# A change to a kernel

A Trainium2 kernel in raw Bass. Each change is traced through the code before it is run; then its result is given, and at the end why.

## The inputs

From the reference program:

~~~python
D_MODEL = 1024
BATCH = 1
SEQ = 512
DEPTH = 2
A_HEADS = 4
A_DK = 64
A_DV = 64
B_HEADS = 8
B_GROUPS = 2
B_HPG = B_HEADS // B_GROUPS
B_DH = 64
C_HEADS = 4
C_DH = 64
MIX_WIDTH = A_HEADS * A_DV + B_HEADS * B_DH + C_HEADS * C_DH
D_FF = 4 * D_MODEL
ROPE_THETA = 500000.0
ROT_DIM = B_DH // 4
EPS = 1e-6
NEG_BIG = -1e30
POS_BIG = 1e30
TINY = 1e-30
HGRN_CHUNK = 64
CMP_BLOCK = 32
CMP_STRIDE = 16
CMP_HIDDEN = 128
SEL_BLOCK = 64
SEL_TOPK = 16
WINDOW = 512
NSA_QBLOCK = 64
FOX_QBLOCK = 128
IN_SPLIT = (
    A_HEADS * A_DK, A_HEADS * A_DK, A_HEADS * A_DV, A_HEADS * A_DV,
    B_HEADS * B_DH,
    B_GROUPS * B_DH, B_GROUPS * B_DH,
    B_GROUPS * B_DH, B_GROUPS * B_DH,
    B_GROUPS * B_DH, B_GROUPS * B_DH,
    3 * B_HEADS,
    C_HEADS * C_DH, C_HEADS * C_DH, C_HEADS * C_DH, C_HEADS,
)
IN_WIDTH = sum(IN_SPLIT)
GRID_W = 64
Q_BLOCK = 128
A_HEAD_DIM = 64
A_ROT = A_HEAD_DIM // 4
A_Q = A_HEADS * 2 * A_HEAD_DIM
A_K = A_HEADS * 2 * A_HEAD_DIM
B_NOPE = 64
def setup_inputs(seed=0):
    out = dict(first_inputs(seed))
    for name, value in second_inputs(seed + 1).items():
        if name != "x":
            out[name + "_2"] = value
    return out
def setup_inputs(seed=0):
    import zlib
    import numpy as np
    out = dict(_drawn_inputs(seed))
    spreads = {}
    factors = {'hgrn_lb_logits': 2.873,
     'hgrn_onorm_g': 4.092,
     'nsa_qn_g': 8.0,
     'nsa_kn_g': 8.0,
     'nsa_cmp_pos': 5.445,
     'fox_qn_g': 5.579,
     'fox_kn_g': 6.067,
     'fox_fb': 27.41,
     'even_lam_q1_2': 7.242,
     'even_lam_k1_2': 8.0,
     'even_lam_q2_2': 8.0,
     'even_lam_k2_2': 6.391,
     'even_subln_g_2': 33.202,
     'even_q_norm_g_2': 8.0,
     'even_w_uq_2': 2.927,
     'even_kv_norm_g_2': 8.0,
     'odd_rel_bias_2': 43.86,
     'b_router_group_2': 6.918,
     'b_router_expert_2': 20.98}
    for name, (base, spread) in spreads.items():
        noise = np.random.default_rng([zlib.crc32(name.encode()), seed]).standard_normal(out[name].shape)
        drawn = base * np.exp(spread * noise) if base else spread * noise
        out[name] = jnp.asarray(drawn.astype(out[name].dtype))
    for name, factor in factors.items():
        out[name] = (out[name] * factor).astype(out[name].dtype)
    return out
~~~

## The kernel

This version passes the check below. Parts that the changes do not touch are left out, as marked.

~~~python
import math
from contextlib import ExitStack
import concourse.bass as bass
from concourse import mybir
F32 = mybir.dt.float32
F32R = mybir.dt.float32r
U32 = mybir.dt.uint32
ALU = mybir.AluOpType
ACT = mybir.ActivationFunctionType
AX = mybir.AxisListType
ADD, SUB, MUL, MAX, MIN = ALU.add, ALU.subtract, ALU.mult, ALU.max, ALU.min
NEG = -1e30
TINY = 1e-30
S, D = 512, 1024
# ... lines 15 to 19 left out
ALPHA = 4 ** 0.25
# ... lines 21 to 26 left out
NCONST = _o
# ... lines 28 to 58 left out
    tok = 2 * (128 * np.arange(4)[None, :, None] + p[:, None, None]) + np.arange(2)[None, None, :]
# ... lines 60 to 87 left out
    reciprocal = tensor_copy = memset = bn_stats = bn_aggr = max = max_index = tensor_single_scalar = _none
# ... lines 89 to 91 left out
        self.S, self.real, self.e, self.seen = S, real, Null(), {}
# ... lines 93 to 95 left out
    def wait_ge(self, name, *key):
        sig = self.S[name]
        if self.counting:
            return
        value = sig.at[key]
        if self.seen.get(name, 0) < value:
            self.seen[name] = value
            self.real.wait_ge(sig.h, value)
# ... lines 104 to 110 left out
    def then(self, name, inst, *key):
        key = key or ("step", self.S[name].n)
        inst.then_inc(*self.S[name](*key))
        self.wait_ge(name, *key)
# ... lines 115 to 121 left out
def bc(ap, axis, n):
    a = ap.unsqueeze(axis)
    sh = list(a.shape)
    sh[axis] = n
    return a.broadcast_to(sh)
# ... lines 127 to 131 left out
def mm(e, out, pairs, start=True, stop=True, skip=False):
# ... lines 133 to 136 left out
class Kern:
    def __init__(self, nc, ctx, A, out, scr):
        self.nc, self.A, self.out, self.xd, self.yd, self.tab = nc, A, out, scr["xd"], scr["yd"], scr["tab"]
        self.total = 52900
# ... lines 141 to 145 left out
        self.bank = [ctx.enter_context(nc.psum_tensor(f"ps{i}", [128, 512], F32)) for i in range(8)]
        self.osem = {n: ctx.enter_context(nc.semaphore("over_" + n)) for n in
                     ("idx", "w", "row", "gath", "turn", "xt", "up", "sig", "v", "down", "y", "out")}
        self.S = Sigs(nc, ctx)
        self.pe, self.dve, self.act = Eng(self.S, nc.tensor), Eng(self.S, nc.vector), Eng(self.S, nc.scalar)
        self.pool, self.sp = Eng(self.S, nc.gpsimd), Eng(self.S, nc.sync)
        self.top = self.pieces = 0
        self.layout()
    def m(self, off, n, parts=128, p0=0):
# ... lines 155 to 161 stand in the diff
        return self.rounded[off, n][:, :]
    def halves(self, off):
        return [self.r(off + 2048 * i, 2048).rearrange("p (k n) -> p k n", k=4) for i in range(2)]
    def block(self, off):
        hs = self.halves(off)
        return lambda kk: hs[kk // 4][:, kk % 4, :]
# ... lines 168 to 172 left out
    def layout(self):
        self.X = self.m(self.alloc(4096), 4096).rearrange("p (t n) -> p t n", t=4)
        self.HTo = self.alloc(4096)
        self.HT = self.m(self.HTo, 4096).rearrange("p (k n) -> p k n", k=8)
        self.slots = [self.alloc(4096) for _ in range(3)]
        self.spare = self.alloc(4096)
# ... lines 179 to 182 left out
        self.ident = const("ident")
# ... lines 184 to 196 left out
        A = self.A
        pairs = [(self.m(co, NCONST), A["c_main"])]
# ... lines 199 to 224 left out
        self.chunks, self.where, self.before, self.freed = weight_chunks(self.A), {}, {}, {}
# ... lines 226 to 252 left out
        sp = self.sp
# ... lines 254 to 273 left out
def dram_chunk(src, k, cols, parts=128):
    c0, n = cols
# ... lines 276 to 331 left out
        self.K, self.S, self.name, self.prev = K, K.S, name, prev.name if prev else None
# ... lines 333 to 348 left out
        K = self.K
# ... lines 350 to 358 left out
        K, S = self.K, self.S
# ... lines 360 to 369 left out
        K = self.K
# ... lines 371 to 376 left out
        K, S = self.K, self.S
# ... lines 378 to 398 left out
class Turn(Stage):
    def __init__(self, K, name, prev, lo, src=None, gain=None, scratch=0):
        self.lo, self.src, self.gain, self.scratch = lo, src, gain, scratch
        super().__init__(K, name, prev)
    def setup(self):
        K = self.K
# ... lines 405 to 416 left out
        K, S = self.K, self.S
# ... lines 418 to 432 left out
        K, S = self.K, self.S
# ... lines 434 to 453 left out
        def high(u):
            act.wait_ge("nx_gain", self.name, u)
            act.e.activation(self.place(self.hr, u), self.gained(u), ACT.Copy).then_inc(*S["nx_hi"](self.name, u))
# ... lines 457 to 462 left out
    def dve(self, dve):
        K, S = self.K, self.S
# ... lines 465 to 481 left out
        v.reciprocal(self.ss, self.ss).then_inc(*S["nx_norm"](self.name, "rec"))
# ... lines 483 to 489 left out
        def low(u):
            dve.wait_ge("nx_hi", self.name, u)
            v.tensor_tensor(self.place(self.lr, u), self.gained(u), self.place(self.hr, u).bitcast(F32),
                            SUB).then_inc(*S["nx_lo"](self.name, u))
# ... lines 494 to 498 left out
class Job:
    def __init__(self, mode, n, chunk, hi, lo, group, first=True, last=True, acts=None, dves=None):
        self.mode, self.n, self.chunk, self.hi, self.lo = mode, n, chunk, hi, lo
        self.group, self.first, self.last, self.acts, self.dves = group, first, last, acts, dves
class Dense(Stage):
    DEPTH = 4
    BANKS = ("dn_ev_a", "dn_ev_v")
    def __init__(self, K, name, prev, jobs, entered=None):
        self.jobs, self.entered = jobs, entered or (prev.name if prev else None)
        super().__init__(K, name, prev)
    def setup(self):
        K = self.K
# ... lines 511 to 513 left out
        for i, (job, kk) in enumerate(self.plan):
            if kk == 7:
                K.frees(job.chunk, "dn_lo", self.p0 + i)
    def piece(self, i):
        K = self.K
        job, kk = self.plan[i]
# ... lines 520 to 522 left out
    def acc(self, job, j):
        return self.K.bank[4 * (job.group % 2) + j]
    def pe(self, pe):
        S = self.S
        pe.wait_end(self.entered)
        for i, (job, kk) in enumerate(self.plan):
            pe.wait_ge("dn_lo", self.p0 + i)
            if kk == 0 and job.first and job.group >= 2:
                for j in range(4):
                    pe.wait_any(self.BANKS, self.name, job.group - 2, j)
            _, wh, wl = self.piece(i)
            self.ready(pe, job, kk)
            xh, xl = job.hi(kk), job.lo(kk)
# ... lines 536 to 542 stand in the diff
            r.then_inc(*S["dn_mm"](self.p0 + i))
            self.pe_beside(pe, i)
    def act(self, act):
        for i in range(3):
            self.high(act, i)
        act.wait_end(self.entered)
        for i, (job, kk) in enumerate(self.plan):
# ... lines 550 to 556 left out
    def high(self, act, i):
        job, kk = self.plan[i]
        w, wh, _ = self.piece(i)
        self.K.wait_weights(act, job.chunk)
        if self.p0 + i >= 4:
            act.wait_ge("dn_mm", self.p0 + i - 4)
        act.e.activation(wh, w, ACT.Copy).then_inc(*self.S["dn_hi"](self.p0 + i))
# ... lines 564 to 567 left out
        for i, (job, kk) in enumerate(self.plan):
# ... lines 569 to 575 left out
    def low(self, dve, i):
        w, wh, wl = self.piece(i)
        dve.wait_ge("dn_hi", self.p0 + i)
        dve.e.tensor_tensor(wl, w, wh.bitcast(F32), SUB).then_inc(*self.S["dn_lo"](self.p0 + i))
# ... lines 580 to 588 left out
        K = self.K
        K.load_weights(K.names.index(self.jobs[-1].chunk))
def copies(dst, view=lambda ps: ps):
    def acts(act, st, job, j, ps):
        if j % 2 == 0:
            act.e.activation(dst(j), view(ps), ACT.Copy).then_inc(*st.S["dn_ev_a"](st.name, job.group, j))
# ... lines 595 to 598 left out
def adds(K, n, alpha=None):
    def dves(dve, st, job, j, ps):
        x = K.X[:, j, 512 * n:512 * n + 512]
        if alpha is None:
            r = dve.e.tensor_tensor(x, x, ps, ADD)
        else:
            r = dve.e.scalar_tensor_tensor(x, x, alpha, ps, MUL, ADD)
        r.then_inc(*st.S["dn_ev_v"](st.name, job.group, j))
    return {"dves": dves}
def head_norm(K, act, dve, name, key, x, n, d, gain, sq, ss):
    S, e = K.S, (act or dve).e
# ... lines 610 to 636 left out
        base = K.L0
        self.l = l
        self.PJ = K.m(base, 4 * 2588).rearrange("p (t n) -> p t n", t=4)
        self.MIXo = base + 4 * 2588
        self.MIX = K.m(self.MIXo, 4096).rearrange("p (t n) -> p t n", t=4)
# ... lines 642 to 647 left out
        self.F = F
        hi, lo = K.block(K.HTo), K.block(F.MIXo)
        jobs = []
        for g, c0 in enumerate(PROJ):
# ... lines 652 to 661 left out
        F, S = self.F, self.S
# ... lines 663 to 670 left out
        F, K, v, jj = self.F, self.K, dve.e, j - 2
# ... lines 672 to 687 left out
        K, F = self.K, self.F
# ... lines 689 to 693 left out
        for g, c0 in enumerate(PROJ):
# ... lines 695 to 707 left out
        K, units, going = self.K, self.units(), []
# ... lines 709 to 733 left out
        self.K, self.F, self.S, self.sid = K, F, K.S, ("np", F.l)
# ... lines 735 to 745 left out
        self.hr = K.m(H0 + 1104, 256).rearrange("p (g i n) -> p g i n", g=2, i=4)
# ... lines 747 to 753 left out
        K, S, l = self.K, self.S, self.F.l
# ... lines 755 to 760 left out
        K, F, S, l = self.K, self.F, self.S, self.F.l
# ... lines 762 to 820 left out
        K, F, S, l = self.K, self.F, self.S, self.F.l
# ... lines 822 to 847 left out
        K, F, S, l, v = self.K, self.F, self.S, self.F.l, dve.e
# ... lines 849 to 913 left out
        self.F, self.N = F, N
        super().__init__(K, name, prev)
    def setup(self):
        K, F = self.K, self.F
        M, W = F.MIXo, F.W
        self.pairs = ((F.T1, F.Kt), tuple(K.m(M + 1024 * i, 1024).rearrange("p (j n) -> p j n", j=2) for i in range(2)))
# ... lines 920 to 927 left out
        K, F, S, sid = self.K, self.F, self.S, self.name
# ... lines 929 to 976 left out
        F, S, sid = self.F, self.S, self.name
# ... lines 978 to 995 left out
        K = self.K
# ... lines 997 to 1000 left out
        F, S, sid, v = self.F, self.S, self.name, dve.e
# ... lines 1002 to 1018 left out
        K, F, S, sid, v = self.K, self.F, self.S, self.name, dve.e
# ... lines 1020 to 1066 left out
class Unit:
    def __init__(self, q, k, nk, mask, v, dv, group, col, first, last, ready=None):
        self.q, self.k, self.nk, self.mask, self.v, self.dv = q, k, nk, mask, v, dv
        self.group, self.col, self.first, self.last, self.ready = group, col, first, last, ready
class Attention(Stage):
    SB, TB, OB = (0, 1, 2), (3, 4), (5, 6, 7)
    def rings(self, off):
        K = self.K
        self.Sb, self.Eb, self.Tb, self.Mb = (
            [K.m(off + 512 * i, 512) for i in r] for r in (range(3), range(3, 7), range(7, 10), range(10, 12)))
    SIZE = 12 * 512
# ... lines 1078 to 1082 left out
    def out(self, g):
        return self.K.bank[self.OB[g % len(self.OB)]]
# ... lines 1085 to 1088 left out
    def dve_first(self, dve):
        pass
    def bias(self, dve, u):
        return self.units[u].mask
    def finish(self, dve, g):
        pass
    def pe_step(self, pe, u):
        pass
    def act_step(self, act, u):
        pass
    def pe(self, pe):
        K, S, sid = self.K, self.S, self.name
# ... lines 1101 to 1124 left out
    def act(self, act):
        K, S, sid = self.K, self.S, self.name
        act.wait_end(self.prev)
        self.act_first(act)
        for ph, u in lagged(len(self.units), 0, 2):
            w = self.units[u]
            if ph == 0:
# ... lines 1132 to 1136 left out
                act.e.activation(self.Eb[u % 4][:, 0:w.nk], src[:, 0:w.nk], ACT.Exp, bias=self.negm(u),
                                 scale=-1.0 if w.mask is not None else 1.0,
# ... lines 1139 to 1145 left out
    def dve(self, dve):
        K, S, sid, v = self.K, self.S, self.name, dve.e
        dve.wait_end(self.prev)
        self.dve_first(dve)
        for ph, u in lagged(len(self.units), 0, 2, 6):
            w = self.units[u]
            if ph == 0:
                s = K.bank[self.SB[u % 3]][:, 0:w.nk]
                if w.mask is not None:
                    m = self.bias(dve, u)
                    dve.wait_ge("at_qk", sid, u)
# ... lines 1157 to 1160 left out
                else:
                    dve.wait_ge("at_qk", sid, u)
                    r = v.tensor_reduce(self.negm(u), s, AX.X, MAX, negate=True)
                r.then_inc(*S["at_max"](sid, u))
# ... lines 1165 to 1175 left out
class Pair:
    def __init__(self, terms, nk, mask, v, group, col, end):
        self.terms, self.nk, self.mask, self.v, self.group, self.col, self.end = terms, nk, mask, v, group, col, end
def three(qh, ql, kh, kl):
    return (qh, kh), (ql, kh), (qh, kl)
class Pairs(Stage):
    RINGS = 14 * 512
    def rings(self, off, scores=0, turned=4, exps=8):
        K = self.K
# ... lines 1185 to 1194 left out
    def turn_bank(self, h):
        return self.K.bank[4 + h]
    def out(self, g):
        return self.K.bank[6 + g % 2]
    def pe_first(self, pe):
        pass
    def act_first(self, act):
# ... lines 1202 to 1207 stand in the diff
        return self.pairs[p].mask[h]
    def weight(self, dve, p):
        r = self.sums(p)
        dve.then("pa_w", dve.e.reciprocal(r, r))
    def pe(self, pe):
        K, S, sid = self.K, self.S, self.name
        pe.wait_end(self.prev)
        self.pe_first(pe)
        opened = set()
# ... lines 1217 to 1222 stand in the diff
                for i in range(3):
                    for h in range(2):
                        q, k = w.terms[h][i]
                        r = pe.e.matmul(self.score_bank(p, h)[:, 0:w.nk], q, k, start=i == 0, stop=i == 2)
                        if i == 2:
                            r.then_inc(*S["pa_qk"](sid, p, h))
# ... lines 1229 to 1240 stand in the diff
                        pe.wait_ge("pa_lo", sid, w.group - 2)
                    first = not self.pe_group(pe, w.group)
                    opened.add(w.group)
                else:
                    first = False
                pe.wait_ge("pa_ea", sid, p)
                pe.wait_ge("pa_ev", sid, p)
# ... lines 1248 to 1254 left out
    def act(self, act):
        K, S, sid = self.K, self.S, self.name
        act.wait_end(self.prev)
        self.act_first(act)
        for ph, p in lagged(len(self.pairs), 0, 2, 4):
            w = self.pairs[p]
            if ph == 0:
                for h in range(2):
                    act.wait_ge("pa_max", sid, p, h)
                    if p >= 3:
                        act.wait_ge("pa_turn", sid, p - 3, h)
                    act.e.activation(self.Eb[p % 3][h][:, 0:w.nk], self.Sb[p % 2][h][:, 0:w.nk], ACT.Exp,
                                     bias=self.negm(p, h), scale=-1.0,
                                     accum_out=self.sums(p, h)).then_inc(*S["pa_exp"](sid, p, h))
            elif ph == 1:
                act.wait_ge("pa_turn", sid, p, 0)
                if p >= 2:
# ... lines 1272 to 1277 stand in the diff
    def dve(self, dve):
        K, S, sid, v = self.K, self.S, self.name, dve.e
        dve.wait_end(self.prev)
        self.dve_first(dve)
        for ph, p in lagged(len(self.pairs), 0, 1, 2, 4):
            w = self.pairs[p]
            if ph == 0:
                for h in range(2):
# ... lines 1286 to 1289 left out
                    v.tensor_tensor_reduce(self.Sb[p % 2][h][:, 0:w.nk], self.score_bank(p, h)[:, 0:w.nk],
                                           m[:, 0:w.nk], -1.0, 3e38, ADD, MIN,
                                           self.negm(p, h)).then_inc(*S["pa_max"](sid, p, h))
# ... lines 1293 to 1298 left out
            elif ph == 2:
                dve.wait_ge("pa_turn", sid, p, 1)
                if p >= 2:
# ... lines 1302 to 1307 stand in the diff
                                SUB).then_inc(*S["pa_lo"](sid, w.group))
class Nsa(Pairs):
    def __init__(self, K, name, prev, F, N, H):
        self.F, self.N, self.H = F, N, H
        super().__init__(K, name, prev)
    def setup(self):
        K, F, N = self.K, self.F, self.N
        self.rings(F.W)
        self.SUM = K.m(K.HTo + 3072 + 256, 128)
# ... lines 1317 to 1319 left out
        self.hr, self.lr = K.halves(K.HTo), K.halves(F.MIXo)
        self.pairs = []
        for i in range(4):
            for t in range(4):
                for kind in range(2):
                    nk, c = 128 * (t + 1), slice(128 * t, 128 * t + 128)
                    terms = []
                    for g in range(2):
                        rows = slice(64 * g, 64 * g + 64)
                        terms.append(three(N.QH[rows, i, c], N.QL[rows, i, c], N.KH[rows, kind, 0:nk],
                                           N.KL[rows, kind, 0:nk]))
                    mask = K.cmask[:, 384 - 128 * t:512]
                    vc = (1408, 1664)[kind]
                    self.pairs.append(Pair(terms, nk, (mask, mask),
                                           lambda g, j, vc=vc: F.PJ[:, j, vc + 64 * g:vc + 64 * g + 64], i, 128 * t,
                                           t == 3 and kind == 1))
    def high(self, g):
        return self.hr[(2 + g) // 4][:, (2 + g) % 4, :]
    def low(self, g):
        return self.lr[(2 + g) // 4][:, (2 + g) % 4, :]
    def ce(self):
        return self.CE.rearrange("p (t h n) -> p t h n", t=4, h=8)
    def pe_first(self, pe):
        K, S, sid, N = self.K, self.S, self.name, self.N
        for t in range(4):
            for h in range(4):
                for gg in range(2):
                    rows, c = slice(64 * gg, 64 * gg + 64), slice(128 * t, 128 * t + 128)
# ... lines 1348 to 1363 left out
    def pe_group(self, pe, i):
        rows = slice(32 * i, 32 * i + 32)
# ... lines 1366 to 1371 left out
    def act_first(self, act):
        K, S, sid = self.K, self.S, self.name
        for b in range(2):
            act.wait_ge("ac_p", sid, "hgrn", b)
            act.e.activation(self.hr[0][:, b, :], K.bank[6 + b][:, :], ACT.Copy).then_inc(*S["ac_a"](sid, "hgrn", b))
        act.wait_ge("ac_v", sid, "sub")
        act.e.activation(self.ce()[:, :, :, 0:31], self.ce()[:, :, :, 0:31], ACT.Exp).then_inc(*S["ac_a"](sid, "exp"))
        for gg in range(2):
            act.wait_ge("ac_p", sid, "turn", gg)
            act.e.activation(self.PT[:, gg], K.bank[2 + gg][:, :].rearrange("p (t n) -> p t n", t=4),
                             ACT.Copy).then_inc(*S["ac_a"](sid, "turn", gg))
    def dve_first(self, dve):
        K, S, sid, v, mx = self.K, self.S, self.name, dve.e, self.mx
        c = self.ce()[:, :, :, 0:31]
        dve.then("ac_v", v.memset(self.CE, 0.0))
        dve.wait_ge("ac_p", sid, "qk")
        for gg in range(2):
            ps = K.bank[gg][:, :].rearrange("p (t h n) -> p t h n", t=4, h=4)
            for t in range(4):
                r = v.tensor_tensor(c[:, t, 4 * gg:4 * gg + 4, :], ps[:, t, :, 0:31], bc(K.cmadd[:, t, 0:31], 1, 4), ADD)
        dve.then("ac_v", r)
        dve.then("ac_v", v.tensor_reduce(mx, c, AX.X, MAX))
        v.tensor_tensor(c, c, bc(mx, 3, 31), SUB).then_inc(*S["ac_v"](sid, "sub"))
        for b in range(2):
            dve.wait_ge("ac_a", sid, "hgrn", b)
            v.tensor_tensor(self.lr[0][:, b, :], K.bank[6 + b][:, :], self.hr[0][:, b, :].bitcast(F32),
                            SUB).then_inc(*S["ac_v"](sid, "hgrn", b))
        dve.wait_ge("ac_a", sid, "exp")
        for t in range(4):
            r = v.tensor_tensor(c[:, t], c[:, t], bc(K.cmmul[:, t, 0:31], 1, 8), MUL)
        dve.then("ac_v", r)
        dve.then("ac_v", v.tensor_reduce(mx, c, AX.X, ADD))
        dve.then("ac_v", v.tensor_scalar(mx, mx, TINY, None, MAX))
        dve.then("ac_v", v.reciprocal(mx, mx))
        dve.then("ac_v", v.tensor_tensor(mx, mx, self.N.gs[:, :, 0:8], MUL))
        v.tensor_tensor(c, c, bc(mx, 3, 31), MUL).then_inc(*S["ac_v"](sid, "p"))
# ... lines 1408 to 1412 left out
class Fox(Pairs):
    def __init__(self, K, name, prev, F):
        self.F = F
        super().__init__(K, name, prev)
    def setup(self):
        K, F = self.K, self.F
# ... lines 1419 to 1426 left out
        self.SUM = K.m(z0 + 48, 32)
        self.Mb = [K.m(K.L0 + 2588 * (1 + i) + 512, 512) for i in range(2)]
        self.hr, self.lr = K.halves(K.HTo), K.halves(F.MIXo)
        self.pairs = []
        for hp in range(2):
            for t in range(4):
                nk, c = 128 * (t + 1), slice(128 * t, 128 * t + 128)
                rows = [slice(64 * h, 64 * h + 64) for h in range(2)]
                terms = [three(self.QH[r, hp, c], self.QL[r, hp, c], self.KH[r, hp, 0:nk], self.KL[r, hp, 0:nk])
                         for r in rows]
                vc = 2328 + 128 * hp
                self.pairs.append(Pair(terms, nk, None, lambda h, j, vc=vc: F.PJ[:, j, vc + 64 * h:vc + 64 * h + 64],
                                       hp, 128 * t, t == 3))
    def high(self, g):
        return self.hr[1][:, 2 + g, :]
    def low(self, g):
        return self.lr[1][:, 2 + g, :]
    def pe_first(self, pe):
        K, F, S, sid = self.K, self.F, self.S, self.name
        lv = self.lf.rearrange("p (t h) -> p t h", t=4)
        for t in range(4):
            for i in range(4):
                r = pe.e.transpose(K.bank[t][:, 128 * i:128 * i + 128], F.PJ[:, t, 1816 + 128 * i:1944 + 128 * i], K.ident)
# ... lines 1450 to 1465 left out
        pe.wait_ge("fx_v", sid, "kl", 3)
        pe.wait_ge("fx_v", sid, "cq")
        pe.wait_ge("fx_a", sid, "nc", 3)
    def act_first(self, act):
        K, S, sid = self.K, self.S, self.name
# ... lines 1471 to 1474 left out
        for t in range(4):
            act.wait_ge("fx_p", sid, "turn", t)
            ps, c = K.bank[t][:, :].rearrange("p (i n) -> p i n", i=4), slice(128 * t, 128 * t + 128)
            act.e.activation(self.QH[:, :, c], ps[:, 0:2, :], ACT.Copy, scale=0.125).then_inc(*S["fx_a"](sid, "q", t))
            act.e.activation(self.KH[:, :, c], ps[:, 2:4, :], ACT.Copy).then_inc(*S["fx_a"](sid, "k", t))
        for h in range(4):
            act.wait_ge("fx_p", sid, "nc", h)
            act.e.activation(self.NC[:, h, :], K.bank[5 + h % 2][:, :], ACT.Copy, scale=-1.0).then_inc(*S["fx_a"](sid, "nc", h))
    def dve_first(self, dve):
        K, F, S, sid, v = self.K, self.F, self.S, self.name, dve.e
        z, lf = self.z, self.lf
        dve.then("fx_v", v.tensor_tensor(z.rearrange("p (t h) -> p t h", t=4), F.PJ[:, :, 2584:2588],
                                         bc(K.g[F.l]["fb"], 1, 4), ADD))
        dve.then("fx_v", v.tensor_scalar(lf, z, -1.0, None, MUL))
        v.tensor_tensor(lf, lf, z, MIN).then_inc(*S["fx_v"](sid, "min"))
        dve.wait_ge("fx_a", sid, "exp")
        v.tensor_scalar(lf, lf, 1.0, None, ADD).then_inc(*S["fx_v"](sid, "one"))
        dve.then("fx_v", v.tensor_scalar(z, z, 0.0, None, MIN))
        dve.wait_ge("fx_a", sid, "ln")
        dve.then("fx_v", v.tensor_tensor(lf, z, lf, SUB), sid, "lf")
        lv = lf.rearrange("p (t h) -> p t h", t=4)
        for h in range(4):
            if h >= 2:
                dve.wait_ge("fx_p", sid, "nc", h - 2)
            v.tensor_copy(self.wide[h % 2].rearrange("p (t n) -> p t n", t=4),
                          bc(lv[:, :, h], 2, 128)).then_inc(*S["fx_v"](sid, "wide", h))
        for t in range(4):
            ps, c = K.bank[t][:, :].rearrange("p (i n) -> p i n", i=4), slice(128 * t, 128 * t + 128)
            dve.wait_ge("fx_a", sid, "k", t)
            v.scalar_tensor_tensor(self.QL[:, :, c], ps[:, 0:2, :], 0.125, self.QH[:, :, c].bitcast(F32), MUL,
                                   SUB).then_inc(*S["fx_v"](sid, "ql", t))
            v.tensor_tensor(self.KL[:, :, c], ps[:, 2:4, :], self.KH[:, :, c].bitcast(F32),
                            SUB).then_inc(*S["fx_v"](sid, "kl", t))
        dve.wait_ge("fx_p", sid, "cq")
        dve.then("fx_v", v.tensor_copy(self.cq, K.bank[4][:, 0:16]), sid, "cq")
        dve.wait_ge("fx_a", sid, "nc", 3)
    def bias(self, dve, p, i):
        (hp, t), nk = divmod(p, 4), self.pairs[p].nk
        m, h = self.Mb[i], 2 * hp + i
        if p:
            dve.wait_ge("pa_max", self.name, p - 1, i)
        dve.then("fx_m", dve.e.scalar_tensor_tensor(m[:, 0:nk], self.NC[:, h, 0:nk], self.cq[:, 4 * t + h:4 * t + h + 1],
                                                    self.K.cmask[:, 384 - 128 * t:512], ADD, ADD), self.name, p, i)
        return m
# ... lines 1519 to 1521 left out
        base = K.L0
# ... lines 1523 to 1525 left out
        hi, lo = K.block(K.HTo), K.block(hlo)
        jobs, g = [], 0
# ... lines 1528 to 1542 left out
        S, i = self.S, 16 * job.half + 4 * job.c + j
# ... lines 1544 to 1554 left out
        S, i, v = self.S, 16 * job.half + 4 * job.c + j, dve.e
# ... lines 1556 to 1567 left out
class Norm(Stage):
    def __init__(self, K, name, prev, gains):
        self.gains = gains
        super().__init__(K, name, prev)
    def act(self, act):
        K, S, sid = self.K, self.S, self.name
# ... lines 1574 to 1577 left out
        for t in range(4):
            act.e.activation(K.X[:, t, :], K.X[:, t, :], ACT.Identity, bias=nb[:, t:t + 1],
                             scale=self.stats()[1][:, t, 1:2]).then_inc(*S["ln_a"](sid, t))
    def stats(self):
        K = self.K
        return (K.small[:, 64:112].rearrange("p (t k n) -> p t k n", t=4, k=2),
                K.small[:, 112:120].rearrange("p (t n) -> p t n", t=4))
    def dve(self, dve):
        K, S, sid, v = self.K, self.S, self.name, dve.e
# ... lines 1587 to 1602 left out
        dve.wait_ge("d_ln", self.gains.names)
# ... lines 1604 to 1611 left out
        self.K, self.l, self.names = K, l, (names, l)
        self.gb, self.bb = K.m(off, 1024), K.m(off + 1024, 1024)
    def load(self, sp):
        for b, n in ((self.gb, "_g_2"), (self.bb, "_b_2")):
            sp.e.dma_start(b, self.K.A[self.names[0] + n][self.l].partition_broadcast(128)).then_inc(
                *self.K.S["d_ln"](self.names))
# ... lines 1618 to 1624 stand in the diff
            sp.wait_end(self.prev)
            self.loads.load(sp)
        super().sp(sp)
class Even:
    def __init__(self, K):
        o, H = K.L0, K.HTo
        self.QKV = K.m(o, 6144).rearrange("p (t n) -> p t n", t=4)
        self.LC = K.m(o + 6144, 1664).rearrange("p (t n) -> p t n", t=4)
        self.lo = o + 7808
        self.MIX = K.m(o + 7808, 4096).rearrange("p (t n) -> p t n", t=4)
        self.ro = o + 11904
        w0 = self.ro + Attention.SIZE
# ... lines 1637 to 1644 left out
        self.SUM = K.m(H + 1416, 64)
# ... lines 1646 to 1656 left out
class Diff(Attention):
    def __init__(self, K, name, prev, M):
        self.M = M
# ... lines 1660 to 1670 left out
    def maps(self, u, m):
        t, h = divmod(u, 4)
        rows = slice(64 * m, 64 * m + 64)
# ... lines 1674 to 1699 left out
    def dve_first(self, dve):
        K, M, S, v = self.K, self.M, self.S, dve.e
        lam_init = 0.8 - 0.6 * math.exp(-0.3 * 0)
        pv = M.lam4.rearrange("p (a b) n -> p a b n", a=2)
        dve.wait_ge("d_even", "even")
        dve.then("df_v", v.tensor_tensor(pv[:, :, 0, :], pv[:, :, 0, :], pv[:, :, 1, :], MUL))
        v.tensor_reduce(M.lam[:, 0:2], pv[:, :, 0, :], AX.X, ADD).then_inc(*S["df_v"]("dots"))
        for t in range(4):
            rope(dve, "df_v", M.QKV[:, t, 0:1024].rearrange("p (n d) -> p n d", n=16), 16, 8, K.rope[:, t, :], M.sc,
                 "rope", t)
        dve.wait_ge("df_lam", "exp")
        dve.then("df_v", v.tensor_tensor(M.lam[:, 2:3], M.lam[:, 1:2], M.lam[:, 0:1], SUB))
        dve.then("df_v", v.tensor_scalar(M.lam[:, 2:3], M.lam[:, 2:3], -lam_init, None, ADD))
        dve.then("df_v", v.tensor_scalar(M.sg, M.sg, 1.0 - lam_init, None, MUL))
# ... lines 1714 to 1873 left out
class Mla(Attention):
# ... lines 1875 to 1877 left out
    def setup(self):
# ... lines 1879 to 1882 left out
        for t in range(4):
            for i in range(4):
                c0 = 128 * (4 * hg + i) + 64
                self.units.append(Unit(M.QT2[:, i, 128 * t:128 * t + 128], M.KT2[:, i, :], 512, None,
                                       lambda j, c0=c0: M.UKV[:, j, c0:c0 + 64], 64, t, 64 * i, i == 0, i == 3))
    def pe_first(self, pe):
        K, M, S, sid, hg = self.K, self.M, self.S, self.name, self.hg
        for t in range(4):
            pe.wait_ge("ml_v", sid, "kf", t)
            for q in range(2):
                if t >= 2:
                    pe.wait_ge("ml_a", sid, t - 2, q)
                for i in range(4):
                    src = M.UQ[:, t, 384 * hg + 96 * i:384 * hg + 96 * i + 96] if q == 0 else M.kf[:, 96 * i:96 * i + 96]
# ... lines 1897 to 1899 left out
    def act_first(self, act):
        K, M, S, sid = self.K, self.M, self.S, self.name
        for t in range(4):
            for q in range(2):
                act.wait_ge("ml_p", sid, t, q)
                act.e.activation((M.QT2, M.KT2)[q][:, :, 128 * t:128 * t + 128],
                                 K.bank[2 * (t % 2) + q][0:96, :].rearrange("p (i n) -> p i n", i=4), ACT.Copy,
                                 scale=(96.0 ** -0.5, 1.0)[q]).then_inc(*S["ml_a"](sid, t, q))
    def dve_first(self, dve):
        M, S, sid, hg, v = self.M, self.S, self.name, self.hg, dve.e
        kv = M.kf.rearrange("p (h d) -> p h d", h=4)
        for t in range(4):
            uk = M.UKV[:, t, 512 * hg:512 * hg + 512].rearrange("p (h d) -> p h d", h=4)
            if t:
                dve.wait_ge("ml_p", sid, t - 1, 1)
            v.tensor_copy(kv[:, :, 0:64], uk[:, :, 0:64]).then_inc(*S["ml_v"](sid, "kn", t))
            v.tensor_copy(kv[:, :, 64:96], bc(M.LC[:, t, 384:416], 1, 4)).then_inc(*S["ml_v"](sid, "kf", t))
    def finish(self, dve, t):
        v, c0 = dve.e, 512 + 256 * self.hg
        r = self.SUM[:, 4 * t:4 * t + 4]
        dve.then("at_f", v.reciprocal(r, r))
# ... lines 1921 to 1995 stand in the diff
        super().__init__(K, name, prev)
    def setup(self):
# ... lines 1998 to 2243 left out
    def act_turned(self, act, e):
        for half in range(2):
            act.wait_ge("ex_turn", self.l, e, half)
            act.e.activation(self.XH[e % 2][:, 4 * half:4 * half + 4, :], self.turned(half),
                             ACT.Copy).then_inc(*self.S["ex_xh"](self.l, e, half))
# ... lines 2249 to 2287 left out
    def dve_turned(self, dve, e):
        for half in range(2):
            k = slice(4 * half, 4 * half + 4)
            dve.wait_ge("ex_xh", self.l, e, half)
            dve.e.tensor_tensor(self.XL[e % 2][:, k, :], self.turned(half), self.XH[e % 2][:, k, :].bitcast(F32),
                                SUB).then_inc(*self.S["ex_xl"](self.l, e, half))
# ... lines 2294 to 2413 left out
class Combine(Stage):
# ... lines 2415 to 2425 left out
    def act(self, act):
        K, l = self.K, self.l
        for t in range(4):
            act.e.activation(K.X[:, t, :], K.X[:, t, :], ACT.Copy, scale=ALPHA).then_inc(*self.S["cb_a"](l, t))
# ... lines 2430 to 2444 left out
def stages(K):
    todo = []
    def add(cls, name, *args, **kw):
        todo.append(cls(K, name, todo[-1] if todo else None, *args, **kw))
        return todo[-1]
    base = K.L0
    add(Setup, "setup")
    for l in range(2):
        F = First(K, l)
        add(Turn, f"norm1_{l}", F.MIXo, gain=K.g[l]["g1"], scratch=F.W)
        add(Proj, f"proj_{l}", F)
        N = NsaPrep(K, F)
# ... lines 2457 to 2463 stand in the diff
    for l in range(2):
        if l == 0:
            M = Even(K)
            add(Turn, "even_x", M.lo, src=lambda t: K.X[:, t, :])
            hi, lo = K.block(K.HTo), K.block(M.lo)
            add(Dense, "even_proj", [
                Job("tok", 512 if c < 3 else 416, ("even", c), hi, lo, c,
                    **copies(lambda j, c=c: M.QKV[:, j, 512 * c:512 * c + 512] if c < 3 else M.LC[:, j, :]))
                for c in range(4)])
            add(Diff, "diff", M)
# ... lines 2474 to 2480 stand in the diff
            qkv = K.m(base, 12288).rearrange("p (t n) -> p t n", t=4)
# ... lines 2482 to 2492 stand in the diff
        E = add(Experts, f"experts_{l}", l, R)
        add(Overflow, f"overflow_{l}", l, R, E)
        gains = Gains(K, l, "ln2", base + 8192)
        add(Combine, f"combine_{l}", l, R, gains)
# ... lines 2497 to 2513 left out
def kernel(**inputs):
# ... lines 2515 to 2525 left out
    for c in range(64):
        c0 = min(max(c - 8, 0), 48)
# ... lines 2528 to 2530 left out
    for n, a in data.items():
        arrays[f"in_{n}"] = a
        A[n] = nc.dram_tensor(f"in_{n}", a.shape, mybir.dt.from_np(a.dtype), kind="ExternalInput").ap()
# ... lines 2534 to 2540 left out
~~~

## The check

Each version is built for the chip and then run in the instruction-level simulator with its race detector on. The run must end, and the outputs must be finite and agree with the reference within bounds. A version can fail by a data race, a semaphore race, a deadlock, NaN or inf, wrong values, a read of memory that it has not written, or a refusal by the build. The simulator fills memory that was never written with NaN and refuses most reads of bytes that still belong to an earlier tile.

## Change 1, to the kernel above

~~~diff
--- before.py
+++ after.py
@@ -155,7 +155,7 @@
         assert off + n <= self.total, (off, n)
         return self.mem[p0:p0 + parts, off:off + n]
     def r(self, off, n):
-        assert off + n <= self.total and n <= 4096, (off, n)
+        assert off + n <= self.total, (off, n)
         if (off, n) not in self.rounded:
             self.rounded[off, n] = self.nc.alloc_sbuf_tensor_at(f"r{off}_{n}", [128, n], F32R,
                                                                 offset=self.at + 4 * off)
@@ -536,7 +536,8 @@
             for j in range(4):
                 c = slice(128 * j, 128 * j + 128)
                 if job.mode == "tok":
-                    o, pairs = self.acc(job, j)[:, 0:job.n], ((xh[:, c], wh), (xh[:, c], wl), (xl[:, c], wh))
+                    rest = xl(j) if callable(xl) else xl[:, c]
+                    o, pairs = self.acc(job, j)[:, 0:job.n], ((xh[:, c], wh), (xh[:, c], wl), (rest, wh))
                 else:
                     o, pairs = self.acc(job, j)[:, :], ((wh[:, c], xh), (wh[:, c], xl), (wl[:, c], xh))
                 r = mm(pe.e, o, pairs, job.first and kk == 0, job.last and kk == 7)
@@ -1202,6 +1203,17 @@
         pass
     def dve_first(self, dve):
         pass
+    def pe_scores_ready(self, pe, p):
+        pass
+    def pe_turn_bank_free(self, pe, p, h):
+        if p:
+            pe.wait_ge("pa_ev" if h else "pa_ea", self.name, p - 1)
+    def pe_turned(self, pe, p):
+        pass
+    def act_turned(self, act, p):
+        pass
+    def dve_turned(self, dve, p):
+        pass
     def pe_group(self, pe, g):
         return False
     def bias(self, dve, p, h):
@@ -1217,6 +1229,7 @@
         for ph, p in lagged(len(self.pairs), 0, 2, 3):
             w = self.pairs[p]
             if ph == 0:
+                self.pe_scores_ready(pe, p)
                 for h in range(2):
                     if p >= 2:
                         pe.wait_ge("pa_max", sid, p - 2, h)
@@ -1229,12 +1242,12 @@
             elif ph == 1:
                 for h in range(2):
                     pe.wait_ge("pa_norm", sid, p, h)
-                    if p:
-                        pe.wait_ge("pa_ev" if h else "pa_ea", sid, p - 1)
+                    self.pe_turn_bank_free(pe, p, h)
                     for j in range(w.nk // 128):
                         c = slice(128 * j, 128 * j + 128)
                         r = pe.e.transpose(self.turn_bank(h)[:, c], self.Eb[p % 3][h][:, c], K.ident)
                     r.then_inc(*S["pa_turn"](sid, p, h))
+                self.pe_turned(pe, p)
             else:
                 if w.group not in opened:
                     if w.group >= 2:
@@ -1272,6 +1285,7 @@
                     act.wait_ge("pa_pv", sid, p - 2)
                 act.e.activation(self.Tb[p % 2][0][:, 0:w.nk], self.turn_bank(0)[:, 0:w.nk],
                                  ACT.Copy).then_inc(*S["pa_ea"](sid, p))
+                self.act_turned(act, p)
             elif w.end:
                 act.wait_ge("pa_pv", sid, p)
                 act.e.activation(self.high(w.group), self.out(w.group)[:, :], ACT.Copy).then_inc(*S["pa_hi"](sid, w.group))
@@ -1302,6 +1316,7 @@
                     dve.wait_ge("pa_pv", sid, p - 2)
                 v.tensor_copy(self.Tb[p % 2][1][:, 0:w.nk],
                               self.turn_bank(1)[:, 0:w.nk]).then_inc(*S["pa_ev"](sid, p))
+                self.dve_turned(dve, p)
             elif w.end:
                 dve.wait_ge("pa_hi", sid, w.group)
                 v.tensor_tensor(self.low(w.group), self.out(w.group)[:, :], self.high(w.group).bitcast(F32),
@@ -1618,7 +1633,7 @@
 class Out(Dense):
     def __init__(self, K, name, prev, chunk, lo, alpha=None, gains=None):
         self.loads = gains
-        jobs = [Job("tok", 512, (*chunk, n), K.block(K.HTo), K.block(lo), n, **adds(K, n, alpha)) for n in range(2)]
+        jobs = [Job("tok", 512, (*chunk, n), K.block(K.HTo), lo, n, **adds(K, n, alpha)) for n in range(2)]
         super().__init__(K, name, prev, jobs)
     def sp(self, sp):
         if self.loads:
@@ -1921,75 +1936,98 @@
         dve.then("at_fin", v.tensor_tensor(self.M.MIX[:, t, c0:c0 + 256].rearrange("p (h d) -> p h d", h=4),
                                            self.out(t)[:, 0:256].rearrange("p (h d) -> p h d", h=4), bc(r, 2, 64), MUL),
                  self.name, t)
-class Odd(Attention):
+class Odd(Pairs):
     def setup(self):
         K = self.K
         o = K.L0
         self.QKV = K.m(o, 12288).rearrange("p (t n) -> p t n", t=4)
         self.rings(o + 12288)
-        w0 = o + 12288 + self.SIZE
-        self.TBs = [K.m(w0 + 896 * i, 896) for i in range(2)]
-        self.QK = [K.m(K.HTo + 1024 * i, 1024) for i in range(3)]
-        self.SUM = K.m(K.HTo + 3072, 128)
-        self.units = []
-        for h in range(16):
-            hp, hh = divmod(h, 2)
-            rows, qb = slice(64 * hh, 64 * hh + 64), self.QK[hp % 3]
+        w0 = o + 12288 + self.RINGS
+        self.tables = [K.m(w0 + 896 * i, 896) for i in range(4)]
+        self.SUM = K.m(w0 + 3584, 128)
+        self.QK = [[K.r(K.spare + 2048 * i + 512 * j, 512) for j in range(4)] for i in range(2)]
+        self.hr = K.halves(K.HTo)
+        self.rest = [K.r(o + 3072 * t, 1024) for t in range(4)]
+        whole = K.r(o, 12288).rearrange("p (t n) -> p t n", t=4)
+        self.lows = [whole[:, :, 128 * g:128 * g + 128] for g in range(8)]
+        self.pairs = []
+        for hp in range(8):
+            qh, ql, kh, kl = self.QK[hp % 2]
             for t in range(4):
-                s0 = 64 * (6 - 2 * t)
-                self.units.append(Unit(qb[rows, 128 * t:128 * t + 128], qb[rows, 512:1024], 512,
-                                       self.TBs[h % 2][:, s0:s0 + 512],
-                                       lambda j, h=h: self.QKV[:, j, 2048 + 64 * h:2112 + 64 * h], 64, h, 64 * t,
-                                       t == 0, t == 3))
-    OB = (5, 6)
+                c, s0 = slice(128 * t, 128 * t + 128), 64 * (6 - 2 * t)
+                rows = [slice(64 * h, 64 * h + 64) for h in range(2)]
+                self.pairs.append(Pair([three(qh[r, c], ql[r, c], kh[r, :], kl[r, :]) for r in rows], 512,
+                                       [self.table(hp, h)[:, s0:s0 + 512] for h in range(2)],
+                                       lambda h, j, c0=2048 + 128 * hp: self.QKV[:, j, c0 + 64 * h:c0 + 64 * h + 64],
+                                       hp, 128 * t, t == 3))
+    def table(self, hp, h):
+        return self.tables[2 * (hp % 2) + h]
+    def high(self, g):
+        return self.hr[g // 4][:, g % 4, :]
+    def low(self, g):
+        return self.lows[g]
+    def lo(self, kk):
+        return lambda j: self.rest[j][:, 128 * kk:128 * kk + 128]
     def sp(self, sp):
         rel = self.K.A["rel"]
         sp.wait_end(self.prev)
         for h in range(16):
-            if h >= 2:
-                sp.wait_ge("at_max", self.name, 4 * (h - 2) + 3)
-            tb, s = self.TBs[h % 2], self.S[f"d_rel{h % 2}"]
+            hp, i = divmod(h, 2)
+            if hp >= 2:
+                sp.wait_ge("pa_max", self.name, 4 * (hp - 2) + 3, i)
+            tb, s = self.table(hp, i), self.S[f"d_rel{h % 4}"]
             sp.e.dma_start(tb[0:64, :], rel[h, :, 1:15, :].rearrange("c j n -> c (j n)")).then_inc(*s(h))
             sp.e.dma_start(tb[64:128, :], rel[h, :, 0:14, :].rearrange("c j n -> c (j n)")).then_inc(*s(h))
-    def turn_heads(self, pe, k):
-        K, S, sid, (hp, q) = self.K, self.S, self.name, divmod(k, 2)
-        if k >= 1:
-            pe.wait_ge("od_a", sid, k - 1)
-        for t in range(4):
-            c = 1024 * q + 128 * hp
-            r = pe.e.transpose(K.bank[7][:, 128 * t:128 * t + 128], self.QKV[:, t, c:c + 128], K.ident)
-        r.then_inc(*S["od_p"](sid, k))
-    def evacuate_heads(self, act, k):
-        K, S, sid, (hp, q) = self.K, self.S, self.name, divmod(k, 2)
-        if hp >= 3:
-            act.wait_ge("at_qk", sid, 8 * (hp - 3) + 7)
-        act.wait_ge("od_p", sid, k)
-        act.e.activation(self.QK[hp % 3][:, 512 * q:512 * q + 512], K.bank[7][:, :], ACT.Copy,
-                         scale=(0.125, 1.0)[q]).then_inc(*S["od_a"](sid, k))
+    def pe_heads(self, pe, hp):
+        K, S, sid = self.K, self.S, self.name
+        for q in range(2):
+            if hp:
+                pe.wait_ge("od_v", sid, hp - 1, q)
+            for t in range(4):
+                c = 1024 * q + 128 * hp
+                r = pe.e.transpose(self.turn_bank(q)[:, 128 * t:128 * t + 128], self.QKV[:, t, c:c + 128], K.ident)
+            r.then_inc(*S["od_p"](sid, hp, q))
+    def act_heads(self, act, hp):
+        for q in range(2):
+            act.wait_ge("od_p", self.name, hp, q)
+            act.e.activation(self.QK[hp % 2][2 * q], self.turn_bank(q)[:, :], ACT.Copy,
+                             scale=(0.125, 1.0)[q]).then_inc(*self.S["od_a"](self.name, hp, q))
+    def dve_heads(self, dve, hp):
+        for q in range(2):
+            dve.wait_ge("od_a", self.name, hp, q)
+            hi, lo = self.QK[hp % 2][2 * q:2 * q + 2]
+            dve.e.scalar_tensor_tensor(lo, self.turn_bank(q)[:, :], (0.125, 1.0)[q], hi.bitcast(F32), MUL,
+                                       SUB).then_inc(*self.S["od_v"](self.name, hp, q))
     def pe_first(self, pe):
-        self.turn_heads(pe, 0)
-        self.turn_heads(pe, 1)
+        self.pe_heads(pe, 0)
+        self.pe_heads(pe, 1)
     def act_first(self, act):
-        self.evacuate_heads(act, 0)
-        self.evacuate_heads(act, 1)
-    def pe_step(self, pe, u):
-        if u % 8 == 0:
-            pe.wait_ge("od_a", self.name, u // 4 + 1)
-        if u % 4 == 0 and u < 56:
-            self.turn_heads(pe, u // 4 + 2)
-    def act_step(self, act, u):
-        if u % 4 == 2 and u < 56:
-            self.evacuate_heads(act, u // 4 + 2)
-    def bias(self, dve, u):
-        dve.wait_ge(f"d_rel{u // 4 % 2}", u // 4)
-        return self.units[u].mask
-    def finish(self, dve, h):
-        v = dve.e
-        r = self.SUM[:, 4 * h:4 * h + 4]
-        dve.then("at_f", v.reciprocal(r, r))
-        dve.then("at_fin", v.tensor_tensor(self.QKV[:, :, 64 * h:64 * h + 64],
-                                           self.out(h)[:, 0:256].rearrange("p (t d) -> p t d", t=4), bc(r, 2, 64), MUL),
-                 self.name, h)
+        self.act_heads(act, 0)
+        self.act_heads(act, 1)
+    def dve_first(self, dve):
+        self.dve_heads(dve, 0)
+        self.dve_heads(dve, 1)
+    def pe_scores_ready(self, pe, p):
+        if p % 4 == 0:
+            pe.wait_ge("od_v", self.name, p // 4, 1)
+    def pe_turn_bank_free(self, pe, p, h):
+        super().pe_turn_bank_free(pe, p, h)
+        pe.wait_ge("od_v", self.name, max(1, min(7, p // 4 + 1)), h)
+    def pe_turned(self, pe, p):
+        if p % 4 == 3 and p < 24:
+            pe.wait_ge("pa_ea", self.name, p)
+            pe.wait_ge("pa_ev", self.name, p)
+            self.pe_heads(pe, p // 4 + 2)
+    def act_turned(self, act, p):
+        if p % 4 == 3 and p < 24:
+            self.act_heads(act, p // 4 + 2)
+    def dve_turned(self, dve, p):
+        if p % 4 == 3 and p < 24:
+            self.dve_heads(dve, p // 4 + 2)
+    def bias(self, dve, p, i):
+        h = 2 * (p // 4) + i
+        dve.wait_ge(f"d_rel{h % 4}", h)
+        return self.pairs[p].mask[i]
 class Router(Stage):
     def __init__(self, K, name, prev, l, ln):
         self.l, self.ln = l, ln.name
@@ -2457,7 +2495,7 @@
         H = add(Hgrn, f"hgrn_{l}", F, N)
         add(Nsa, f"nsa_{l}", F, N, H)
         add(Fox, f"fox_{l}", F)
-        add(Out, f"out_{l}", ("o", l), F.MIXo)
+        add(Out, f"out_{l}", ("o", l), K.block(F.MIXo))
         hlo = base + 16384
         add(Turn, f"norm2_{l}", hlo, gain=K.g[l]["g2"], scratch=hlo + 4096)
         add(Ffn, f"ffn_{l}", l, hlo)
@@ -2474,7 +2512,8 @@
             add(MlaProj, "mla_proj", M)
             for hg in range(2):
                 add(Mla, f"mla_{hg}", M, hg)
-            mixed, lo, chunk = lambda t: M.MIX[:, t, :], base, ("even_o",)
+            add(Turn, "mix2_0", base, src=lambda t: M.MIX[:, t, :])
+            lo_of, chunk = K.block(base), ("even_o",)
         else:
             lo = base + 12288
             add(Turn, "odd_x", lo, src=lambda t: K.X[:, t, :])
@@ -2482,11 +2521,9 @@
             add(Dense, "odd_proj", [
                 Job("tok", 512, ("odd", c), K.block(K.HTo), K.block(lo), c,
                     **copies(lambda j, c=c: qkv[:, j, 512 * c:512 * c + 512])) for c in range(6)])
-            add(Odd, "odd")
-            mixed, chunk = lambda t: qkv[:, t, 0:1024], ("odd_o",)
+            lo_of, chunk = add(Odd, "odd").lo, ("odd_o",)
         gains = Gains(K, l, "ln1", base + 22300)
-        add(Turn, f"mix2_{l}", lo, src=mixed)
-        add(Out, f"out2_{l}", chunk, lo, alpha=ALPHA, gains=gains)
+        add(Out, f"out2_{l}", chunk, lo_of, alpha=ALPHA, gains=gains)
         ln = add(Norm, f"ln1_{l}", gains)
         add(Turn, f"route_x_{l}", None, src=lambda t: K.X[:, t, :])
         R = add(Router, f"router_{l}", l, ln)
~~~

### Trace

1. The hunks, in order.
- `r`: drops `n <= 4096`.
- `Dense.pe`: the third "tok" pair takes `xl(j)` when `xl` is callable.
- `Pairs`: five new hooks, called in `pe`, `act` and `dve`. `pe_turn_bank_free` holds the old `pa_ea`/`pa_ev` wait.
- `Out`: `lo` arrives as a function of `kk`.
- `Odd`: moves from `Attention` to `Pairs`. New are `tables` (4), `SUM`, `QK` in `K.spare`, `whole` over all of `QKV`, and `rest` and `lows` over its Q columns. Head transposes use banks 4 and 5, with semaphores `od_p`, `od_a`, `od_v`; the table loads use `d_rel0..3`.
- `stages`: `mix2_0` stays, `mix2_1` goes, and `out2_1` reads `Odd.lo`.

2. Space. `w0 = o + 12288 + 7168 = o + 19456`. The tables end at o+23040 and `SUM` ends at o+23168. `First` places `MIXo` at base+10352 with 4096 words, and the passing `Gains` ends at base+24348, so the new end is below a bound already in use. `QK` spans `K.spare` to +2048+1536+512 = +4096, exactly the allocation.

3. Do the `Gains` at base+22300..24348 collide with the tables? `tables[3]` covers 22144..23040 and `SUM` covers 23040..23168, so both overlap. `Out.sp` runs `sp.wait_end(self.prev)` before `self.loads.load(sp)`, and `prev` is now "odd". The load follows the whole stage. The weight prefetch in `load_weights` and any use of `K.spare` by it are left out.

4. Banks 4 and 5 at the start. `pe_heads(0)` writes bank 4 (q=0) and bank 5 (q=1). ACT waits on `od_p`(0,q) and reads. DVE waits on `od_a`(0,q) before it reads the same bank, so the two readers do not overlap. `pe_heads(1)` waits `od_v`(0,q) before overwriting. On DVE, `dve_first` runs both heads before any pair. ACT's read of bank 4 for hp=1 follows `od_p`(1,0), which follows `od_v`(0,0). The chain has no cycle.

5. Banks 4 and 5 in the loop. The extra wait is `od_v`(max(1, min(7, p//4+1)), h).
- p=0..3 gives hp 1, written in `dve_first`.
- p=3 then runs `pe_heads(2)` after `pa_ea`(3) and `pa_ev`(3), so both evacuations are complete.
- p=4 waits hp 2, issued at `dve_turned(3)`.
- p=23 issues hp 7. p=24..27 gives 7, and p=28..31 gives min(7, 8) = 7.

Every key exists. ACT's `act_heads` read of bank 5 follows `od_p`, which follows `pa_ev`(p), so it is clear of DVE's `tensor_copy` of that bank.

6. Does `act_heads(hp+2)` overwrite `QK[hp % 2]` under a score matmul? Take p=3: it writes `QK[0]`, which pairs 0..3 read. Their matmuls precede the transposes of `pe_heads(2)` on TensorE. The Trainium skill, "TensorE: Matmul & The Clock Gate", states that matmuls start and end in program order, so `od_p`(2,q) covers them. With lags 0, 2, 3, turn 3 runs at step 5, when scores 4 and 5 are issued, and those read `QK[1]`. Score 8 at step 8 waits `od_v`(2,1) through `pe_scores_ready`. That DVE increment follows (2,0) and `od_a`(2,1), so all four tiles are ready.

7. Can the new waits form a cycle? The body of `lagged` is left out, so both orders inside a step are considered.
- PE turn 3 (step 5) waits `pa_ea`(3), which is ACT phase 1 at ACT step 5. Before it ACT may do exp 5, needing `pa_max`(5), hence score 5, and `pa_turn`(2). If phases run ascending, PE issues score 5 before turn 3. If they run descending, ACT does phase 1 before exp 5.
- `pa_ev`(3) is DVE phase 2 at DVE step 5. Before it come max 5, with `d_rel` for h=2,3 loaded without waits, and norm 4, needing exp 4 from ACT step 4. It also needs `pa_pv`(1), PE step 4.
- ACT then blocks on `od_p`(2,q), which PE issues next. DVE blocks on `od_a`, which ACT issues next.

All of these resolve. SP's wait `pa_max`(4(hp−2)+3, i) for hp=2 is pair 3, long before `bias` of pair 8 needs `d_rel0` key 4.

8. DMA semaphores. Each `d_rel{h % 4}` takes two DMAs under key h. The two-increment form with `s(h)` is unchanged; `Sigs` is left out. The next use, h+4, is issued after `pa_max`(4hp+3, i). That follows DVE's wait for both DMAs of h and its last read of the table. One slot has one semaphore, so no two loads of different heads are in flight on it.

9. `low(g)` writes `whole[:, :, 128g:128g+128]`, which is the Q columns 128g.. of every token tile t, at o+3072t+128g. Those bytes were read by `pe_heads(g)` with q=0. The write follows `pa_hi`(g), `pa_pv`(4g+3), and hence those transposes in TensorE order. Heads g+1 onward use other columns, and V starts at 2048. `rest[j][:, 128kk:128kk+128]` sits at o+3072j+128kk, the bytes of `lows[kk][:, j, :]`: feature block kk on partitions, token tile j. This matches the old `xl[:, c]`. All eight blocks of each `rest[j]` are written, though under the name `r{o}_12288`, not `r{..}_1024`. Both alias the same addresses. How the simulator treats two float32r names over one range is not printed.

10. Operand shapes of the low subtraction. The line is `v.tensor_tensor(self.low(w.group), self.out(w.group)[:, :], self.high(w.group).bitcast(F32), SUB)`. For `Nsa` and `Fox` all three are [128, 512]. For `Odd` the output is [128, 4, 128] with outer step 3072, while both inputs stay [128, 512]. The element count is 512 on each side and the stream order t, then column, gives the right placement. The dimensions differ, however. Wherever the printed code pairs a three-dimensional view with a bank, it rearranges the bank first, as in `K.bank[2 + gg][:, :].rearrange("p (t n) -> p t n", t=4)` and in `Mla.finish`. Here no rearrange is present. The Trainium skill, "DVE: scalar operands, raw-bit mode, write accounting and state across instructions", demands only that the written count match the destination pattern, which holds. Whether the builder compares shapes or counts, the Trainium skill does not say.

11. Removed `mix2_1`. `HT` is now written by `high(g)` through `K.halves(K.HTo)`, the names that `K.block` reads, for g=0..7. `QK` and `SUM` no longer live in `HT`. The sums need 32 pairs × 2 = 64 of the 128 words of `SUM` if indexed per pair and head; `sums` is left out. The 0.125 scale appears in both high and low parts. `out2_1` enters by `pe.wait_end("odd")`. The output bank columns 128t and the per-head partition split follow the left-out PV lines, with group hp holding features 128hp.. as `high(kk)` expects.

12. Weighing. Banks, `QK`, tables and semaphores all close on quoted waits, and no cycle appears. Two points stay open on the printed lines: the shape difference in step 10, which would show as a build refusal, and the aliased names in step 9. Neither is shown to break a stated rule. The riskiest new access is the overwrite of banks 4 and 5 by `pe_heads` mid-loop, closed by the `pa_ea`/`pa_ev` waits in `pe_turned` and the `od_v` wait in `pe_turn_bank_free`. The forecast is a pass, with the build refusal as the main alternative.

Verdict before the run: it passes the check (chance of passing: 57 in 100).

### Result

The version read memory that it had not written, or went out of bounds.

~~~text
RuntimeError: Attempt to read data for sbuf tensor r28088_1024_120 (id: 79) accessed memory that's potentially conflicting with
  - r28088_12288_124 (line 160, 
~~~

## Trying a fix

Step 9 names the fault: `out2_1` reads `r28088_1024_120`, which is `rest[0]`, while its bytes were written as `r28088_12288_124`, which is `whole`. The message is cut after `line 160,`. The read needs the writer's name; four `rest` tensors could not take one `low` write, so `rest` should slice `whole`.

~~~diff
--- before.py
+++ after.py
@@ -1948,6 +1948,6 @@
         self.QK = [[K.r(K.spare + 2048 * i + 512 * j, 512) for j in range(4)] for i in range(2)]
         self.hr = K.halves(K.HTo)
-        self.rest = [K.r(o + 3072 * t, 1024) for t in range(4)]
         whole = K.r(o, 12288).rearrange("p (t n) -> p t n", t=4)
+        self.rest = [whole[:, t, 0:1024] for t in range(4)]
         self.lows = [whole[:, :, 128 * g:128 * g + 128] for g in range(8)]
         self.pairs = []
~~~

`rest[j]` keeps its address and width, so `lo` yields the same [128, 128] blocks, now under the tensor that `low` wrote. No space, wait or count changes. The run had reached the read of the low part, so most of `Odd` was already simulated. What may remain is a fault hidden behind that read: a wrong placement from the unequal shapes of the subtraction, or a race in the later stages. A pass is the likelier outcome. Chance of passing: 84 in 100.

The patched version passed the check.

The run confirms that reading through `whole` satisfies the simulator and that the unequal shapes of the subtraction build and give values within bounds; the patched version was not run on a chip. The instructions keep their addresses, waits and order, so the patch only quiets the check: `rest` no longer has tensors of its own, and the program does the same as before. It gives up no overlap and no part of the change.

## Why change 1 failed

The deciding rule comes from the check: the simulator refuses most reads of bytes that still belong to another tensor. `r` allocates a separate tensor for each `(off, n)`, so equal addresses do not make two names one tensor. The passing kernel was protected because `block` goes through `halves`, and the cache `self.rounded` returned one tensor to writer and reader.

By the code only the checker objects: the addresses agree and `pe.wait_end(self.entered)` precedes the read. The failing version on a chip is not run.

The trace in hindsight. Step 9 reached the place and left it open with "How the simulator treats two float32r names over one range is not printed." The description of the check states that most reads of bytes still belonging to an earlier tile are refused. The code showed the rest: `r` allocates a new tensor per `(off, n)`, and `rest` appears only in `lo`, as a read. Step 12 then said "Neither is shown to break a stated rule", which was false for the alias; it assumed that equal addresses suffice. The read occurs on every schedule, so it should have ranked first.

Step 10's suspicion, a build refusal over operand shapes, did not come true: the failing version was built and reached the simulator, and the patched version keeps the shape difference and passes. The counts o+19456, o+23040, o+23168 and base+24348 hold on recount.

To carry over. When a change adds a tensor allocated at a fixed SBUF offset, as `K.r(off, n)` does, check that its reader and its writer use the same `(off, n)` name. The simulator can refuse a read through one name of bytes last written under another, even when addresses and waits are right; a name that is only ever read is the plainest sign.
